# A change to a kernel

A Trainium2 kernel in raw Bass. Each change is traced through the code before it is run; then its result is given, and at the end why.

## The inputs

From the reference program:

~~~python
D_MODEL = 1024
BATCH = 1
SEQ = 256
DEPTH = 2
SSD_EXPAND = 2
SSD_INNER = SSD_EXPAND * D_MODEL
SSD_HEAD_DIM = 64
SSD_HEADS = SSD_INNER // SSD_HEAD_DIM
SSD_GROUPS = 4
SSD_STATE = 128
SSD_CONV = 5
SSD_CHUNK = 128
SSD_CONV_CH = SSD_INNER + 2 * SSD_GROUPS * SSD_STATE
DIFF_HEAD_DIM = 64
DIFF_HEADS = D_MODEL // (2 * DIFF_HEAD_DIM)
DIFF_WIDTH = DIFF_HEADS * 2 * DIFF_HEAD_DIM
Q_BLOCK = 128
ROPE_THETA = 10000.0
MEM_TOKENS = 256
CROSS_HEADS = 4
CROSS_HEAD_DIM = D_MODEL // CROSS_HEADS
CROSS_WIDTH = CROSS_HEADS * CROSS_HEAD_DIM
N_BRANCH = 3
IN_COLS = (SSD_INNER + SSD_CONV_CH + 2 * SSD_HEADS + 4 * DIFF_WIDTH
           + 2 * CROSS_WIDTH + N_BRANCH * D_MODEL)
DEEPNORM_ALPHA = (2 * DEPTH) ** 0.25
DEEPNORM_BETA = (8 * DEPTH) ** -0.25
NORM_EPS = 1e-5
N_META = 16
CONV_GROUPS = 8
CONV_GROUP_DIM = 64
D_CONV = CONV_GROUPS * CONV_GROUP_DIM
CONV_WIDTH = 3
MLA_HEADS = 8
QK_NOPE = 64
QK_ROPE = 32
V_HEAD = 64
Q_LORA = 256
KV_LORA = 128
NEG_INF = -1e30
def setup_inputs(seed=0):
    out = dict(first_inputs(seed))
    for name, value in second_inputs(seed + 1).items():
        if name != "x":
            out[name + "_2"] = value
    return out
def setup_inputs(seed=0):
    import zlib
    import numpy as np
    out = dict(_drawn_inputs(seed))
    spreads = {}
    factors = {'mem': 6.403,
     'conv_b': 8.0,
     'd_skip': 8.0,
     'ssd_norm_w': 8.0,
     'diff_lam': 8.0,
     'diff_norm_w': 8.0,
     'w_mem_kv': 6.037,
     'w_br_cross': 6.103,
     'gate_b': 8.0,
     'ln_g': 3.697,
     'ln_b': 3.611,
     'mix_b_gate_2': 8.0,
     'q_norm_g_2': 8.0,
     'kv_norm_g_2': 8.0}
    for name, (base, spread) in spreads.items():
        noise = np.random.default_rng([zlib.crc32(name.encode()), seed]).standard_normal(out[name].shape)
        drawn = base * np.exp(spread * noise) if base else spread * noise
        out[name] = __import__('jax').numpy.asarray(drawn.astype(out[name].dtype))
    for name, factor in factors.items():
        out[name] = (out[name] * factor).astype(out[name].dtype)
    return out
~~~

## The kernel

This version passes the check below. Parts that the changes do not touch are left out, as marked.

~~~python
import math
from contextlib import ExitStack
import concourse.bass as bass
from concourse import mybir
import numpy as np
F32 = mybir.dt.float32
F32R = mybir.dt.float32r
I32 = mybir.dt.int32
ACT = mybir.ActivationFunctionType
ALU = mybir.AluOpType
AXX = mybir.AxisListType.X
ds = bass.ds
P = 128
D = 1024
KT = D // P
DEPTH = 2
SEQ = 256
META = 16
TOK2 = META + SEQ
TOK_TILES = [(0, 128), (128, 128), (256, 16)]
SSD_INNER, SSD_HEADS, GROUPS, HEADS_PER_GROUP = 2048, 32, 4, 8
# ... lines 22 to 37 left out
D_FF = 2816
FT = D_FF // P
# ... lines 40 to 67 left out
PARTS = 4
# ... lines 69 to 98 left out
def constants():
# ... lines 100 to 108 left out
    def rot(first, width, n):
        m = np.zeros((n, n), np.float32)
        h = width // 2
        for s in range(first, n, width):
# ... lines 113 to 128 left out
    c[:META, K_CAUS2 + 2 * P:K_CAUS2 + TOK2] = tri[:META, :META]
# ... lines 130 to 132 left out
def build(nc, a):
    ctx = ExitStack()
    with ctx:
        def sb(name, shape, dt=F32):
            return ctx.enter_context(nc.sbuf_tensor(name, shape, dt))
        def sem(name):
            return ctx.enter_context(nc.semaphore(name))
        def overlaid(name, shape):
            at = -(-nc.sbuf_base // 32) * 32
            return sb(name, shape), nc.alloc_sbuf_tensor_at(name + "_r", shape, F32R, offset=at)
        raw = sb("raw", [P, RAW, KT, 2 * P])
        w_hi = sb("w_hi", [P, PARTS, KT, P], F32R)
# ... lines 145 to 157 stand in the diff
        pb_all = sb("pb_all", [P, DEPTH, PB_ROWS])
        pc_all = sb("pc_all", [P, DEPTH, PC_ROWS])
        w_dt = sb("w_dt", [P, DEPTH, KT, 2 * SSD_HEADS])
        w_dt_hi = sb("w_dt_hi", [P, DEPTH, KT, 2 * SSD_HEADS], F32R)
        w_dt_lo = sb("w_dt_lo", [P, DEPTH, KT, 2 * SSD_HEADS], F32R)
        dt_bias = sb("dt_bias_b", [P, DEPTH, 64])
        neg_a = sb("neg_a", [P, DEPTH, 64])
        skip_all = sb("skip_all", [P, DEPTH, SSD_HEADS])
        skip = sb("skip", [P, DEPTH, 16])
        cosT = sb("cosT", [P, SEQ])
        sinT = sb("sinT", [P, SEQ])
        lam = sb("lam", [P, DEPTH, 8])
        dt_tok = sb("dt_tok", [P, 2, 64])
        a_tok = sb("a_tok", [P, 2, 64])
        cum_tok = sb("cum_tok", [P, 2, 64])
        head_sel = sb("head_sel", [P, SSD_HEADS], F32R)
        norm_bias = sb("norm_bias", [P, KT])
        y_sq = sb("y_sq", [P, 2, SEQ])
        y_sum = sb("y_sum", [P, SEQ])
        rs_ssd = sb("rs_ssd", [P, 2, SEQ])
        stats = sb("stats", [P, 64])
        ps = [ctx.enter_context(nc.psum_tensor(f"ps{i}", [P, 512], F32)) for i in range(8)]
        def view(buf, at, n, w):
            return buf[:, at:at + n * w].rearrange("p (n w) -> p n w", w=w)
        ident = const[:, K_ID:K_ID + P]
        ones = const[:, K_ONES:K_ONES + P]
        mu, ml = const[:, K_MU:K_MU + 2 * P], const[:, K_ML:K_ML + 2 * P]
        y_ssd = view(big, 0, 16, SEQ)
        y_diff = view(big, 4096, 8, SEQ)
        y_cross = view(big, 6144, 8, SEQ)
        y_all = view(big, 0, 32, SEQ)
# ... lines 189 to 194 stand in the diff
        lat_sq = view(big, 1024 + 8 * TOK2, 3, TOK2)
        y_conv = view(big, FT * TOK2, 4, TOK2)
        y2_lo = view(big_r, FT * TOK2, 8, TOK2)
        gate1 = view(gates, 0, 24, SEQ)
        gate2 = view(gates, 0, 16, TOK2)
        raw_third = view(scratch, SCRATCH - KT * 2 * P, KT, 2 * P)
        def raw_at(slot):
            return raw_third if slot == RAW else raw[:, slot, :, :]
        def turning(Q, p):
# ... lines 204 to 209 left out
        class Cut:
            def __init__(self, at=0):
                self.at = at
            def __call__(self, n, w):
                v = view(scratch, self.at, n, w)
                self.at += n * w
                assert self.at <= SCRATCH
# ... lines 217 to 221 left out
        idle = gates[:, 0:SEQ]
        meta_tok = view(gates, 1536, 1, D)
        rows_a, rows_b, rows_c = [view(gates, 2560 + 256 * n, DEPTH, P) for n in range(3)]
        lam_in = view(gates, 3328, DEPTH, 256)
        ang, red = view(gates, 3840, 1, SEQ), view(gates, 4096, 4, SEQ)
        pos_i = gates[:, 5120:5120 + SEQ].bitcast(I32)
# ... lines 228 to 238 left out
        decay = view(big, 4096, 4, 768)
        dt_x = view(big, 4096, 8, 128)
# ... lines 241 to 268 left out
        out_tok = view(big, 0, 2, D)
# ... lines 270 to 280 left out
        gd = sem("tile_done")
        gf = [sem(f"bank_free{i}") for i in range(2)]
# ... lines 283 to 304 left out
        def _(sp):
# ... lines 306 to 397 left out
            with sp.Fori(0, DEPTH) as l:
# ... lines 399 to 404 left out
                with sp.Fori(0, 4) as i:
# ... lines 406 to 408 left out
                    sp.wait_ge(gd, l * (2 * L2_H) + i * 10 + (2 * (BASE2_H + M3_H) - 4))
                    for h in range(2):
                        for to, of, n in ((0, 0, QD), (QD, QD - ROPE // 2, ROPE // 2), (QD + ROPE // 2, NOPE, ROPE // 2)):
                            sp.dma_start(w_uq[:, :, h * P + to:h * P + to + n],
                                         wcols("w_uq_2", l, 0, 2, i * (2 * QD) + (h * QD + of), n)).then_inc(S["mla_weights"], 16)
# ... lines 414 to 431 left out
        def _(pool):
            def add_bias(NL, n):
                pool.wait_ge(S["bias_ready"], NL + 1)
                pool.wait_ge(S["x_ready"], NL * KT + KT + KT)
                for o in range(KT):
                    x = xT[:, o, TOK2 - n:TOK2]
# ... lines 438 to 463 left out
        def _(pe):
            mm = pe.matmul
            def bank(T, k):
                pe.wait_ge(gf[k % 2], T + k // 2 + 1)
            def tile(T, k, out, pairs):
                bank(T, k)
                n = len(pairs)
                for j, (w, x) in enumerate(pairs):
                    m = mm(out, w, x, start=(j == 0), stop=(j == n - 1))
                return m.then_inc(gd, 1)
            def read(T, k):
                pe.wait_ge(gf[k % 2], T + k // 2 + 2)
            def split(Q, p):
                pe.wait_ge(lo_ready, 4 * Q + p + 1 + LO_CREDIT)
            def passes(out, s, j, x, xj, first, last):
                wh, wl, xh, xl = w_hi[:, s, j, :], w_lo[:, s, j, :], x[0][:, xj, :], x[1][:, xj, :]
# ... lines 480 to 485 stand in the diff
                split(Q, p)
                out = (own or ps[k % 2])[:, 0:n]
# ... lines 488 to 497 stand in the diff
                for o in range(3):
                    split(Q, o)
                outs = (ps[0][:, 0:n], ps[1][:, 0:n], ps[6][:, 0:n])
                for j in range(KT):
                    pe.wait_ge(S["x_hi_ready"], ready + j + 1)
                    for o, out in enumerate(outs):
                        mm(out, w_hi[:, o, j, :], x[0][:, j, :], start=(j == 0), stop=False)
                    for o, out in enumerate(outs):
                        mm(out, w_lo[:, o, j, :], x[0][:, j, :], start=False, stop=False)
                    pe.wait_ge(S["x_ready"], ready + j + 1)
                    for o, out in enumerate(outs):
                        m = mm(out, w_hi[:, o, j, :], x[1][:, j, :], start=False, stop=(j == KT - 1))
                        if j == KT - 1:
                            m.then_inc(gd, 1)
# ... lines 512 to 520 left out
            def off_part(T, o, n):
                read(T, o)
                m = mm(ps[4][:, 0:n], const[:, K_MEAN:K_MEAN + P], xT[:, o, TOK2 - n:TOK2], start=False, stop=(o == KT - 1))
# ... lines 524 to 568 left out
            def turn_late():
# ... lines 570 to 572 left out
                for f in range(KT):
                    m = pe.transpose(ps[4][:, SEQ + f * META:SEQ + (f + 1) * META], meta_tok[0:META, 0, f * P:(f + 1) * P],
                                     const[0:META, K_ID:K_ID + META])
                m.then_inc(S["late_turned"], 1)
            def first_tile():
                bank(0, 0)
# ... lines 579 to 585 left out
                m.then_inc(gd, 1)
# ... lines 587 to 592 left out
            for l in range(DEPTH):
                L, LH = l * L1_Q, l * L1_H + SETUP_H
                def dt_tiles():
                    pe.wait_ge(S["dt_lo_ready"], l + 1)
                    for t in range(2):
                        out = ps[2 + t][:, 0:64]
                        for j in range(KT):
                            xh, xl = [x[:, j, META + t * P:META + (t + 1) * P] for x in (x_hi, x_lo)]
# ... lines 601 to 605 left out
                def cumulate():
                    pe.wait_ge(S["a_ready"], l + 1)
                    for d, t, parts in ((0, 0, ((tri_le, 0),)), (0, 1, ((ones, 0), (tri_le, 1))),
                                        (1, 1, ((tri_ge, 1),)), (1, 0, ((ones, 1), (tri_ge, 0)))):
                        c = slice(d * SSD_HEADS, (d + 1) * SSD_HEADS)
# ... lines 611 to 613 left out
                    fwd, bwd = slice(0, SSD_HEADS), slice(SSD_HEADS, 2 * SSD_HEADS)
# ... lines 615 to 619 left out
                for g in range(GROUPS):
                    Q, T, G = L + g * 4 + A_Q, LH + g * 8 + A_H, l * GROUPS + g
                    if g == 0:
                        if l == 0:
                            first_tile()
                        else:
                            first_three(Q, T, x1, l * KT, SEQ)
                        dt_tiles()
                    for k in range(3 if g == 0 else 0, 9):
                        if l == g == 0 and k == 3:
                            pe.wait_ge(S["rows_free"], 1)
                        proj(Q, T, k, k, x1, own=ps[5] if g == 0 and k == 3 else None)
# ... lines 632 to 645 left out
                    if g == 0:
                        for k in range(9, 9 + 1):
                            proj(Q, T, k, k, x1)
# ... lines 649 to 658 left out
                    def head_pair(p):
# ... lines 660 to 665 left out
                        for n, (d, t, w, q) in enumerate(((0, 0, slice(0, 256), slice(0, SEQ)), (0, 1, slice(256, 384), slice(P, SEQ)),
                                                          (1, 0, slice(384, 512), slice(0, P)), (1, 1, slice(512, 768), slice(0, SEQ)))):
# ... lines 668 to 675 left out
                    for j in range(HEADS_PER_GROUP):
                        if j < 7 and (g or j >= 1):
                            proj(Q, T, 9 + j, 9 + j, x1)
                        if j + 2 < HEADS_PER_GROUP:
                            spread_rows(j + 2)
                        if j % 2 == 1:
                            head_pair(j // 2)
                def square_sum():
                    pe.wait_ge(S["sq_added"], l * 16 + 16)
                    mm(ps[7][:, 0:SEQ], ones, y_sum[:, :], start=True, stop=True).then_inc(S["ssq_done"], 1)
                for i in range(4):
                    Q, T, N = L + i * 4 + B_Q, LH + i * 8 + B_H, l * 4 + i
                    def token_tile(k, p, t, x):
                        bank(T, k)
                        split(Q, p + 1)
# ... lines 691 to 697 stand in the diff
                            m = mm(out, xl, wh, start=False, stop=(j == KT - 1))
                        m.then_inc(gd, 1)
                    for k in range(4):
                        proj(Q, T, k, k, x1)
                    token_tile(4, 4, 0, x1)
                    pe.wait_ge(S["att_ready"], N + 1)
                    read(T, 2)
                    read(T, 3)
                    for n in range(4):
                        mm(ps[2 + n // 2][:, (n % 2) * SEQ:(n % 2 + 1) * SEQ], const[:, K_ROT:K_ROT + P], qk_raw[:, n, :],
                           start=True, stop=True).then_inc(S["rot_done"], 1)
                    token_tile(5, 4, 1, x1)
                    proj(Q, T, 6, 6, x1)
                    pe.wait_ge(S["cross_ready"], N + 1)
                    pe.wait_ge(S["qk_ready"], N * 4 + 4)
                    for h in range(2):
                        for c in range(2):
                            r = slice(c * DIFF_DIM, (c + 1) * DIFF_DIM)
# ... lines 716 to 719 left out
                    proj(Q, T, 7, 7, x1)
                    if i == 0:
                        square_sum()
                    for k in (8, 9):
                        proj(Q, T, k, k, mem)
# ... lines 725 to 734 left out
                    proj(Q, T, 12, 12, x1)
# ... lines 736 to 742 left out
                    proj(Q, T, 13, 13, x1)
                    proj(Q, T, 14, 14, x1)
# ... lines 745 to 757 left out
                    proj(Q, T, 15, 15, x1)
# ... lines 759 to 768 left out
                with pe.Fori(0, 4) as i:
                    Q, T = L + i * 2 + C_Q, LH + i * 3 + C_H
                    for u in range(2):
                        for o in range(2):
                            if u == 0:
                                bank(T, o)
                            split(Q, 2 * u + o)
                            for j in range(KT):
                                if j % 4 == 0:
                                    pe.wait_ge(S["y_split"], l * 8 + (2 * u + j // 4 + 1))
                                m = passes(ps[o][:, 0:SEQ], 2 * u + o, j, y1, KT * u + j, u + j == 0, u == 1 and j == KT - 1)
                            m.then_inc(gd if u else S["branch_part"], 1)
                    for b in (2, 3):
                        for o in range(2):
                            bank(T, 2 * b - 2 + o)
                            split(Q, 2 * b + o)
                            for j in range(KT):
                                if o == 0 and j % 4 == 0:
                                    pe.wait_ge(S["y_split"], l * 8 + (2 * b + j // 4 + 1))
                                m = passes(ps[o][:, 0:SEQ], (2 * b + o) % PARTS, j, y1, KT * b + j, j == 0, j == KT - 1)
# ... lines 789 to 808 stand in the diff
                    square_first(NL, n)
                    last_sums(T, NL, n)
                project_out(L + D_Q, LH + D_H, l, x1, SEQ, l * 4, heads=3)
            def feed_forward(f, Q, T, NL, x, size):
                first_three(Q, T, x, NL * KT, size)
                proj(Q, T, 3, 3, x, size, own=ps[5])
# ... lines 815 to 820 stand in the diff
                            if u == 0:
                                bank(T + FT, 2 * n + o)
                            p = 6 * n + 2 * u + o
                            split(Q + DN_Q, p)
                            if n == o == 0:
# ... lines 826 to 832 stand in the diff
                off_first(NL, size)
                square_first(NL, size)
                last_sums(T + FT, NL, size)
            for l in range(DEPTH):
                L, LH, NL = l * L2_Q + BASE2_Q, l * L2_H + BASE2_H, l * 3 + DEPTH
                size, x_kept = kept(l), x2 if kept(l) == TOK2 else x1
                feed_forward(l * 2, L, LH, NL, x2, TOK2)
                Q, T = L + M1_Q, LH + M1_H
                first_three(Q, T, x2, NL * KT + KT, TOK2)
                for k in range(3, 6):
                    proj(Q, T, k, k, x2, TOK2, own=ps[5] if k == 3 else None)
# ... lines 844 to 850 left out
                for k in range(6, 16):
                    proj(Q, T, k, k, x2, TOK2)
                with pe.Fori(0, 4) as i:
# ... lines 854 to 863 left out
                    pe.wait_ge(gf[1], T + 3)
                    mm(ps[1][:, 0:2 * VH].rearrange("p (h c) -> p h c", h=2), lat[:, 2, P:2 * P], wv, start=True, stop=True)
                    m = mm(ps[1][0:META, 2 * VH:4 * VH].rearrange("p (h c) -> p h c", h=2), lat[:, 2, 2 * P:TOK2], wv,
                           start=True, stop=True)
                    m.then_inc(gd, 1)
                    proj(Q, T, 6, 0, x_kept, size)
                    proj(Q, T, 7, 1, x_kept, size)
# ... lines 871 to 874 left out
                    for h in range(2):
                        mm(ps[2 + 2 * h][:, 0:P], q_head[0:QD, h, 0:P], k_head[0:QD, h, 0:P], start=True, stop=True)
                        mm(ps[2 + 2 * h][:, P:3 * P], q_head[0:QD, h, P:2 * P], k_head[0:QD, h, 0:2 * P], start=True, stop=True)
                        mm(ps[3 + 2 * h][0:META, 0:TOK2], q_head[0:QD, h, 2 * P:TOK2], k_head[0:QD, h, :], start=True,
                           stop=True).then_inc(S["s2_done"], 1)
                    proj(Q, T, 8, 2, x_kept, size)
                    proj(Q, T, 9, 3, x_kept, size)
                    for h in range(2):
# ... lines 883 to 887 left out
                        for kt, at, n in ((0, 2 * P, P), (1, TOK2 + P, P), (2, 2 * TOK2 - P, META)):
                            m = pe.transpose(b[0:n, at:at + META], p_h2[0:META, h, kt * P:kt * P + n], const[0:META, K_ID:K_ID + META])
# ... lines 890 to 893 left out
                    for h in range(2):
                        r, c = slice(h * VH, (h + 1) * VH), slice(h * VH, (h + 1) * VH)
# ... lines 896 to 898 left out
                        m = mm(ps[2][r, 2 * P:TOK2], v2_tok[0:META, 2, c], pT[0:META, h, 2 * TOK2 - P:2 * TOK2 - P + META],
                               start=False, stop=True, skip_group_check=True)
                    m.then_inc(S["pv2_done"], 1)
                for i in range(2):
                    Q, T = L + i + M4_Q, LH + i * 4 + M4_H
                    pe.wait_ge(S["mla_ready"], l * 4 + 4)
                    for k in range(8):
                        p, b = 2 * (k // 4) + k % 2, k // 2 % 2
                        if i == 0 and k < 2:
                            bank(T, k)
# ... lines 909 to 912 left out
                        proj(Q, T, k, p, [y[:, :, TOK2 - size:TOK2] for y in y2], size, 4 * b, 4, own=m4_bank[k % 4])
# ... lines 914 to 922 left out
        def _(act):
# ... lines 924 to 927 left out
            def done(T, k):
                act.wait_ge(gd, T * 2 + k + 1)
            turned_layers = 0
            def split(Q, p):
                slot = slot_of(Q, p)
                if p % 2 == 0:
                    if turning(Q, p):
                        act.wait_ge(wr[slot], RAW_COUNT[2 * Q + p // 2] * UNIT_INC)
                    else:
                        act.wait_ge(wr[slot], (Q + p // PARTS) * UNIT_INC + (1 - RAW_LESS * turned_layers) * UNIT_INC)
                copy(w_hi[:, p % PARTS, :, :], raw_at(slot)[:, :, (p % 2) * P:(p % 2 + 1) * P]).then_inc(hi_ready, 1)
# ... lines 939 to 943 left out
            def first_squares(NL, b_col, params, n):
                copy(norm_bias[:, :], params[:, ds(b_col, KT)]).then_inc(S["bias_ready"], 1)
                c = slice(TOK2 - n, TOK2)
                for h in range(2):
                    act.wait_ge(S["centred"], NL * 2 + h + 1)
                    t = slice(2 * h, 2 * h + 2)
                    fn(squares[:, t, 0:n], xT[:, t, c], ACT.Square).then_inc(S["sq_ready"], 1)
            def square(T, o, n):
                act.wait_ge(gf[o % 2], T + o // 2 + 2)
                fn(squares[:, o, 0:n], xT[:, o, TOK2 - n:TOK2], ACT.Square).then_inc(S["sq_ready"], 1)
            def layer_norm(NL, eps, n, last_split, final=False):
# ... lines 955 to 962 left out
                for o in range(KT):
                    act.wait_ge(S["ln_scaled"], NL * KT + o + 1)
                    fn(x_hi[:, o, c], xT[:, o, c], ACT.Identity, bias=norm_bias[:, o:o + 1]).then_inc(S["x_hi_ready"], 1)
# ... lines 966 to 974 left out
            def x_first(b):
                act.wait_ge(S["x_turned"], b + 1)
                copy(x_hi[:, 2 * b:2 * b + 2, META:TOK2], pair(x_banks[b])).then_inc(S["x_hi_ready"], 2)
# ... lines 978 to 1003 left out
            def x_copy(b):
                act.wait_ge(S["x_ready"], KT)
                copy(xT[:, 2 * b:2 * b + 2, META:TOK2], pair(x_banks[b])).then_inc(S["xT_ready"], 1)
            def late_copies():
# ... lines 1008 to 1012 left out
                copy(x_hi[:, :, 0:META], meta).then_inc(S["late_free"], 1)
# ... lines 1014 to 1016 left out
            for l in range(DEPTH):
                L, LH = l * L1_Q, l * L1_H + SETUP_H
                turned_layers = l + 1
                for g in range(GROUPS):
# ... lines 1021 to 1029 left out
                    for j in range(6):
                        done(T, j)
                        bank = {2: ps[6], 3: ps[5]}.get(j, ps[j % 2]) if g == 0 else ps[j % 2]
                        copy(conv_in[:, j, 2:2 + SEQ], bank[:, 0:SEQ]).then_inc(gf[j % 2], 1)
                        act.drain()
                        first = g * 4 + j if j < 4 else g + 16 + 4 * (j - 4)
                        fn(xbc[:, j, :], conv_in[:, j, 0:SEQ], ACT.Identity, scale=taps[:, ds(l * PA_ROWS + first, 1)],
                           bias=pb_[:, ds(l * PB_ROWS + first + PB_CONVB, 1)]).then_inc(S["first_tap"], 1)
# ... lines 1038 to 1050 left out
                    def z_tile(j):
# ... lines 1052 to 1055 left out
                        fn((z_t if j < 2 else xbc_t)[:, j % 2, :], ps[j % 2][:, 0:SEQ], ACT.Tanh, scale=0.5).then_inc(gf[j % 2], 1)
# ... lines 1057 to 1070 left out
                    def decays(j):
# ... lines 1072 to 1079 left out
                        fn(decay[:, j % 4, :], expo[:, j % 2, :], ACT.Exp, scale=-1.0).then_inc(S["decay_ready"], 1)
                    def gate(j):
                        done(T, 10 + j)
                        fn(gate1[:, ds(g * 6 + j, 1), :].rearrange("p a s -> p (a s)"), ps[j % 2][:, 0:SEQ], ACT.Tanh, scale=0.5,
                           bias=pb_[:, ds(l * PB_ROWS + g * 6 + (PB_GATE + j), 1)]).then_inc(gf[j % 2], 1)
# ... lines 1085 to 1105 left out
                def y_first(c):
                    copy(y_hi[:, 4 * c:4 * c + 4, :], y_all[:, 4 * c:4 * c + 4, :]).then_inc(S["y_hi_ready"], 1)
                for i in range(4):
                    Q, T, N = L + i * 4 + B_Q, LH + i * 8 + B_H, l * 4 + i
                    def evac(k, out, scale=1.0):
                        done(T, k)
                        copy(out, ps[k % 2][:, 0:SEQ], scale).then_inc(gf[k % 2], 1)
# ... lines 1113 to 1152 left out
                    for e in range(2):
                        done(T, 12 + e)
                        fn(dg[:, e, :], ps[e][:, 0:SEQ], ACT.Tanh, scale=0.5).then_inc(S["dg_tanh"], 1)
# ... lines 1156 to 1162 left out
                    fn(cg_t[:, 0, :], ps[0][:, 0:SEQ], ACT.Tanh, scale=0.5).then_inc(S["cg_tanh"], 1)
# ... lines 1164 to 1171 left out
                    fn(cg_t[:, 1, :], ps[1][:, 0:SEQ], ACT.Tanh, scale=0.5).then_inc(S["cg_tanh"], 1)
# ... lines 1173 to 1182 left out
                for i in range(4):
# ... lines 1184 to 1195 left out
                    copy(x_hi[:, ds(i * 2, 2), META:TOK2], m_sum).then_inc(S["merged_hi"], 1)
# ... lines 1197 to 1206 left out
            def feed_forward(f, Q, T, NL, b_col, size, final=False):
                def hidden_hi(i, j):
                    act.wait_ge(gf[j], T + i * 2 + 3)
                    copy(h_hi[:, ds(i * 2 + j, 1), 0:size].rearrange("p a s -> p (a s)"), ff_h[:, j, 0:size]).then_inc(S["h_hi_ready"], 1)
                for j in range(2):
                    done(T, j)
                    fn(ff_t[:, j, 0:size], ps[j][:, 0:size], ACT.Tanh, scale=0.5).then_inc(S["ff_tanh"], 1)
# ... lines 1214 to 1219 left out
                with act.Fori(1, FT // 2) as i:
                    for j in range(2):
                        done(T + i * 2, j)
                        fn(ff_t[:, j, 0:size], ps[j][:, 0:size], ACT.Tanh, scale=0.5).then_inc(S["ff_tanh"], 1)
# ... lines 1224 to 1244 left out
            for l in range(DEPTH):
# ... lines 1246 to 1249 left out
                def evac(T, k, out, scale=1.0, m=P, bank=None):
                    done(T, k)
                    copy(out, (bank or ps[k % 2])[0:m, 0:TOK2], scale).then_inc(gf[k % 2], 1)
# ... lines 1253 to 1270 left out
                for i in range(4):
                    Q, T, N = L + i + M3_Q, LH + i * 5 + M3_H, l * 4 + i
                    def gate(j):
                        done(T, 6 + j)
                        fn(gate2[:, i * 4 + j, 0:size], ps[j % 2][:, 0:size], ACT.Tanh, scale=0.5,
                           bias=pc_[:, ds(row + i * 4 + (PC_GATE + j), 1)]).then_inc(gf[j % 2], 1)
                    for h in range(2):
                        done(T, h)
                        copy(q_head[0:QD, h, :], ps[h][0:QD, 0:TOK2], MLA_SCALE)
                        copy(q_rot[NOPE:QD, h, :], ps[h][QD:P, 0:TOK2], MLA_SCALE).then_inc(gf[h], 1)
# ... lines 1281 to 1283 left out
                    copy(v2_tok[:, 0, :], ps[0][:, 0:2 * VH]).then_inc(gf[0], 1)
                    done(T, 5)
                    copy(v2_tok[:, 1, :], ps[1][:, 0:2 * VH])
                    copy(v2_tok[0:META, 2, :], ps[1][0:META, 2 * VH:4 * VH]).then_inc(gf[1], 1)
# ... lines 1288 to 1290 left out
                    for h in range(2):
# ... lines 1292 to 1295 left out
                        fn(p_h2[0:META, h, :], s_m2[0:META, h, :], ACT.Exp, bias=stats[0:META, 34 + 3 * h:35 + 3 * h],
                           accum_out=stats[0:META, 40 + 3 * h:41 + 3 * h]).then_inc(S["p2_ready"], 1)
                    for h in range(2):
# ... lines 1299 to 1301 left out
                        copy(pT[0:META, h, 2 * TOK2 - P:2 * TOK2 - P + META],
                             ps[6 + h][0:META, 2 * TOK2 - P:2 * TOK2 - P + META]).then_inc(S["p2T_ready"], 1)
# ... lines 1304 to 1310 left out
                    copy(y2_hi[:, ds(i + 4, 1), :].rearrange("p a s -> p (a s)"), ps[2][:, 0:TOK2]).then_inc(S["mla_hi"], 1)
                    split(Q, 7)
                for q in range(4):
# ... lines 1314 to 1317 left out
                    copy(x_hi[:, 2 * q:2 * q + 2, TOK2 - size:TOK2], m_sum2[:, :, 0:size]).then_inc(S["merged_hi"], 1)
# ... lines 1319 to 1332 left out
            for o in range(KT):
                act.wait_ge(S["ln_scaled"], (4 * DEPTH - 1) * KT + o + 1)
                fn(xT[:, o, META:TOK2], xT[:, o, META:TOK2], ACT.Identity, bias=norm_bias[:, o:o + 1]).then_inc(S["x_out"], 1)
# ... lines 1336 to 1338 left out
        def _(v):
            tt, ts, stt = v.tensor_tensor, v.tensor_scalar, v.scalar_tensor_tensor
            taps, pb_, pc_ = [t[:, :, :].rearrange("p l n -> p (l n)") for t in (pa_all, pb_all, pc_all)]
            def done(T, k):
                v.wait_ge(gd, T * 2 + k + 1)
            def read(T, k):
                v.wait_ge(gf[k % 2], T + k // 2 + 2)
            hh_f, conv_f, mla_f = h_hi.bitcast(F32), y2_hi[:, 0:4, :].bitcast(F32), y2_hi[:, 4:8, :].bitcast(F32)
            xh_f, wh_f = x_hi[:, :, :].bitcast(F32), w_hi[:, :, :, :].bitcast(F32)
# ... lines 1348 to 1351 left out
            def split(Q, p):
                v.wait_ge(hi_ready, 4 * Q + p + 1)
                tt(w_lo[:, p % PARTS, :, :], raw_at(slot_of(Q, p))[:, :, (p % 2) * P:(p % 2 + 1) * P], wh_f[:, p % PARTS, :, :],
                   ALU.subtract).then_inc(lo_ready, 1)
            for s in (gf[0], gf[1], S["att_ready"], S["cross_ready"], S["mla_ready"]):
# ... lines 1357 to 1367 left out
            for c in (C1, C2, C3):
                v.drain()
                stt(an, red[:, 3, :], -c, an, ALU.mult, ALU.add)
# ... lines 1371 to 1374 left out
            stt(red[:, 1, :], an, math.pi / 2, red[:, 2, :], ALU.add, ALU.add)
            v.drain()
            ts(red[:, 1, :], red[:, 1, :], PI_DOWN, -PI_DOWN, ALU.min, ALU.max).then_inc(S["angles_ready"], 1)
            def pair(bank):
                return bank[:, :].rearrange("p (f s) -> p f s", f=2)
            for b in range(4):
                v.wait_ge(S["mem_hi_ready"], b + 1)
                t = slice(2 * b, 2 * b + 2)
                tt(mem_lo[:, t, :], pair(mem_banks[b]), mem_hi[:, t, :].bitcast(F32), ALU.subtract).then_inc(S["mem_ready"], 1)
            def x_rest(b):
                v.wait_ge(S["x_hi_ready"], 2 * b + 2)
                t = slice(2 * b, 2 * b + 2)
                tt(x_lo[:, t, META:TOK2], pair(x_banks[b]), xh_f[:, t, META:TOK2], ALU.subtract).then_inc(S["x_ready"], 2)
# ... lines 1388 to 1390 left out
            for p in range(PARTS):
# ... lines 1392 to 1405 left out
                    v.memset(lam[:, l, 1:2], 0.5 * (1.0 - LAMBDA_INIT[l]))
                v.drain()
                for l in range(DEPTH):
                    tt(lam[:, l, 0:1], lam[:, l, 2:3], stats[:, 4 + 2 * l:5 + 2 * l], ALU.subtract)
            def meta_rest():
                v.wait_ge(S["late_free"], 1)
                tt(x_lo[:, :, 0:META], xT[:, :, 0:META], xh_f[:, :, 0:META], ALU.subtract)
            dt_weights(0)
            lam_products()
            def sum_tile(T, NL, o, scale, n, third=None):
# ... lines 1416 to 1426 stand in the diff
                tt(x_sum[:, :, 0:n], xT[:, 0:2, c], xT[:, 2:4, c], ALU.add)
                v.drain()
                tt(x_sum[:, 0, 0:n], x_sum[:, 0, 0:n], x_sum[:, 1, 0:n], ALU.add).then_inc(S["x_summed"], 1)
            def centre(NL, scale, n):
                c = slice(TOK2 - n, TOK2)
                v.wait_ge(S["mean_done"], NL + 1)
                t = xT[:, SUB:KT, c]
                stt(t, t, scale, wide(ps[2][:, 0:n], KT - SUB), ALU.mult, ALU.subtract)
                for h in range(2):
                    t = xT[:, 2 * h:2 * h + 2, c]
                    tt(t, t, wide(ps[2][:, 0:n], 2), ALU.subtract).then_inc(S["centred"], 1)
                v.drain()
            def sum_squares(NL, n):
                c = slice(TOK2 - n, TOK2)
                v.drain()
                tt(off_sum[:, 0:n], xT[:, 4, c], xT[:, 5, c], ALU.add).then_inc(S["off_summed"], 1)
# ... lines 1443 to 1449 left out
            def layer_norm(NL, g_col, b_col, params, n, last_split, final=False):
                c = slice(TOK2 - n, TOK2)
                def less_offset(o):
                    t = xT[:, o:o + 2, c]
                    tt(t, t, wide(ps[4][:, 0:n], 2), ALU.subtract)
                def scaled(o):
                    stt(xT[:, o, c], xT[:, o, c], params[:, ds(g_col + o, 1)], rstd[:, 0:n], ALU.mult,
                        ALU.mult).then_inc(S["ln_scaled"], 1)
                def lower(o):
                    v.wait_ge(S["x_hi_ready"], NL * KT + KT + o + 1)
                    stt(x_lo[:, o, c], xT[:, o, c], params[:, ds(b_col + o, 1)], xh_f[:, o, c], ALU.add,
# ... lines 1461 to 1498 left out
            for l in range(DEPTH):
                L, LH = l * L1_Q, l * L1_H + SETUP_H
                def dt_exponent():
# ... lines 1502 to 1506 left out
                    stt(dt_x[:, 1, :], dt_x[:, 0, :], -1.0, dt_x[:, 0, :], ALU.mult, ALU.min).then_inc(S["dt_pre"], 1)
# ... lines 1508 to 1535 left out
                for g in range(GROUPS):
                    Q, T, G = L + g * 4 + A_Q, LH + g * 8 + A_H, l * GROUPS + g
                    def conv(j):
                        first = g * 4 + j if j < 4 else g + 16 + 4 * (j - 4)
# ... lines 1540 to 1547 left out
                    def conv_silu(j):
                        v.wait_ge(S["conv_tanh"], G * 6 + j + 1)
                        stt(xbc[:, j, :], xbc_t[:, j % 2, :], 1.0, xbc[:, j, :], ALU.add, ALU.mult).then_inc(S["conv_ready"], 1)
# ... lines 1551 to 1570 left out
                    for t in range(2):
                        v.wait_ge(S["xs_turned"], G * 2 + t + 1)
                        for d in range(2):
                            first = d * SSD_HEADS + g * HEADS_PER_GROUP
# ... lines 1575 to 1615 left out
                def y_rest(c):
                    v.wait_ge(S["y_hi_ready"], l * 8 + c + 1)
                    t = slice(4 * c, 4 * c + 4)
                    tt(y_lo[:, t, :], y_all[:, t, :], y_hi[:, t, :].bitcast(F32), ALU.subtract).then_inc(S["y_split"], 1)
# ... lines 1620 to 1622 left out
                for i in range(4):
# ... lines 1624 to 1663 left out
                    def silu_gate(k, e, t_buf, out, ready):
                        v.wait_ge(S[ready], N * 2 + e + 1)
                        stt(out[:, e, :], t_buf[:, e, :], 1.0, ps[k % 2][:, 0:SEQ], ALU.add, ALU.mult).then_inc(gf[k % 2], 1)
# ... lines 1667 to 1700 left out
                    stt(flat(y_cross[:, ds(i * 2, 2), :]), ps[4][:, :], 0.5, flat(cg_s), ALU.mult, ALU.mult).then_inc(S["cross_ready"], 1)
# ... lines 1702 to 1705 left out
                for i in range(4):
# ... lines 1707 to 1713 left out
                    for b in range(3):
                        for o in range(2):
                            done(T, 2 * b + o)
                            stt(part[:, 2 * b + o, :], flat(gate1[:, ds(i * 2 + b * KT + o, 1), :]), 1.0, ps[o][:, 0:SEQ],
                                ALU.add, ALU.mult).then_inc(gf[o], 1)
# ... lines 1719 to 1727 left out
                    tt(x_lo[:, ds(i * 2, 2), META:TOK2], m_sum, xh_f[:, ds(i * 2, 2), META:TOK2], ALU.subtract).then_inc(S["merged_ready"], 1)
# ... lines 1729 to 1739 left out
            def feed_forward(f, Q, T, NL, g_col, b_col, size, final=False):
                def gated(i, j):
                    v.wait_ge(S["ff_tanh"], f * FT + i * 2 + j + 1)
                    stt(ff_g[:, j, 0:size], ff_t[:, j, 0:size], 1.0, ps[j][:, 0:size], ALU.add, ALU.mult).then_inc(gf[j], 1)
                def product(i, j, up):
                    done(T + i * 2, 2 + j)
                    tt(ff_h[:, j, 0:size], ff_g[:, j, 0:size], up[:, 0:size], ALU.mult).then_inc(gf[j], 1)
                def hidden_lo(i, j):
                    v.wait_ge(S["h_hi_ready"], f * FT + i * 2 + j + 1)
# ... lines 1749 to 1785 left out
            for l in range(DEPTH):
# ... lines 1787 to 1826 left out
                for k in range(4):
                    read(T, 8 + k)
                    done(T, 12 + k)
                    tt(cu[:, k, 2:2 + TOK2], c_in[:, k, :], ps[k % 2][:, 0:TOK2], ALU.mult).then_inc(gf[k % 2], 1)
# ... lines 1831 to 1834 left out
                for i in range(4):
# ... lines 1836 to 1854 left out
                    for h in range(2):
# ... lines 1856 to 1862 left out
                        ts(p_h2[0:META, h, :], p_h2[0:META, h, :], stats[0:META, w + 2:w + 3], None, ALU.mult).then_inc(S["p2_norm"], 1)
# ... lines 1864 to 1868 left out
                    tt(flat(y2_lo[:, ds(i + 4, 1), :]), ps[2][:, 0:TOK2], flat(mla_f[:, ds(i, 1), :]), ALU.subtract).then_inc(S["mla_ready"], 1)
                    split(Q, 7)
                def merged_rest(q):
# ... lines 1872 to 1874 left out
                    tt(x_lo[:, t, c], m_sum2[:, :, 0:size], xh_f[:, t, c], ALU.subtract).then_inc(S["merged_ready"], 1)
                for q in range(4):
                    Q, T = L + q // 2 + M4_Q, LH + q // 2 * 4 + M4_H
                    v.drain()
                    for n in range(4):
# ... lines 1880 to 1883 left out
                        stt(part2[:, n, 0:size], gate2[:, b * KT + 2 * q + o, 0:size], 1.0, m4_bank[n][:, 0:size], ALU.add,
                            ALU.mult).then_inc(gf[o], 1)
# ... lines 1886 to 1926 left out
~~~

## The check

Each version is built for the chip and then run in the instruction-level simulator with its race detector on. The run must end, and the outputs must be finite and agree with the reference within bounds. A version can fail by a data race, a semaphore race, a deadlock, NaN or inf, wrong values, a read of memory that it has not written, or a refusal by the build. The simulator fills memory that was never written with NaN and refuses most reads of bytes that still belong to an earlier tile.

## Change 1, to the kernel above

~~~diff
--- before.py
+++ after.py
@@ -145,13 +145,16 @@
         w_lo = sb("w_lo", [P, PARTS, KT, P], F32R)
         const = sb("const", [P, K_COLS])
         xT = sb("xT", [P, KT, TOK2])
-        x_hi = sb("x_hi", [P, KT, TOK2], F32R)
-        x_lo = sb("x_lo", [P, KT, TOK2], F32R)
+        x_both = sb("x_both", [P, 2, KT, TOK2], F32R)
+        x_hi, x_lo = x_both[:, 0, :, :], x_both[:, 1, :, :]
         mem_hi = sb("mem_hi", [P, KT, SEQ], F32R)
         mem_lo = sb("mem_lo", [P, KT, SEQ], F32R)
+        gates_at = -(-nc.sbuf_base // 32) * 32
         gates, gates_r = overlaid("gates", [P, 6144])
         big_at = -(-nc.sbuf_base // 32) * 32
         big, big_r = overlaid("big", [P, 8192])
+        assert big_at == gates_at + 4 * 6144
+        gates_big = nc.alloc_sbuf_tensor_at("gates_big", [P, 2, 6144], F32R, offset=gates_at)
         cum_rows = nc.alloc_sbuf_tensor_at("cum_rows", [P, 2 * SEQ], F32R, offset=big_at + 4 * 7168)
         scratch, scratch_r = overlaid("scratch", [P, SCRATCH])
         pa_all = sb("pa_all", [P, DEPTH, PA_ROWS])
@@ -189,6 +192,7 @@
         y_lo = view(big_r, 0, 32, SEQ)
         y_hi = view(scratch_r, 0, 32, SEQ)
         h_hi, h_lo = view(big_r, 0, FT, TOK2), view(gates_r, 0, FT, TOK2)
+        h_both = gates_big[:, :, 0:FT * TOK2].rearrange("p h (k s) -> p h k s", s=TOK2)
         w_uq = view(big, 0, 2, 2 * P)
         w_ukv = view(big, 4 * P, 1, 2 * P)
         y2_hi = view(big_r, 1024, 8, TOK2)
@@ -480,6 +484,15 @@
                 mm(out, wh, xh, start=first, stop=False)
                 mm(out, wh, xl, start=False, stop=False)
                 return mm(out, wl, xh, start=False, stop=last)
+            def wide_passes(out, s, j, x, xj, first, last):
+                mm(out[:, 0:2 * SEQ].rearrange("p (h s) -> p h s", h=2), w_hi[:, s, j, :], x[2][:, :, xj, :], start=first, stop=False)
+                return mm(out[:, 0:SEQ], w_lo[:, s, j, :], x[0][:, xj, :], start=False, stop=last)
+            def wide_proj(Q, T, k, p, x):
+                bank(T, k)
+                split(Q, p)
+                for j in range(KT):
+                    m = wide_passes(ps[k % 2], p % PARTS, j, x, j, j == 0, j == KT - 1)
+                return m.then_inc(gd, 1)
             def proj(Q, T, k, p, x, n=SEQ, j0=0, nk=KT, own=None):
                 if own is None:
                     bank(T, k)
@@ -488,10 +501,10 @@
                 for j in range(j0, j0 + nk):
                     m = passes(out, p % PARTS, j, x, j, j == j0, j == j0 + nk - 1)
                 return m.then_inc(gd, 1)
-            x1 = (x_hi[:, :, META:TOK2], x_lo[:, :, META:TOK2])
+            x1 = (x_hi[:, :, META:TOK2], x_lo[:, :, META:TOK2], x_both[:, :, :, META:TOK2])
             x2 = (x_hi, x_lo)
             mem = (mem_hi, mem_lo)
-            y1, y2, hidden = (y_hi, y_lo), (y2_hi, y2_lo), (h_hi, h_lo)
+            y1, y2 = (y_hi, y_lo), (y2_hi, y2_lo)
             def first_three(Q, T, x, ready, n):
                 for o in range(2):
                     bank(T, o)
@@ -691,7 +704,7 @@
                         out = ps[k % 2][:, 0:SEQ].rearrange("p (a c) -> p a c", a=2)
                         s = p % PARTS
                         for j in range(KT):
-                            xh, xl = [v[:, j, t * P:(t + 1) * P] for v in x]
+                            xh, xl = [v[:, j, t * P:(t + 1) * P] for v in x[0:2]]
                             wh, wl = w_hi[:, s:s + 2, j, :], w_lo[:, s:s + 2, j, :]
                             mm(out, xh, wh, start=(j == 0), stop=False)
                             mm(out, xh, wl, start=False, stop=False)
@@ -789,20 +802,25 @@
                             m.then_inc(gd, 1)
                 def project_out(Q, T, NL, x, n, merged, other_bank=0, heads=2):
                     pe.wait_ge(S["merged_ready"], merged + 3)
-                    outs = [(ps[0], ps[1], ps[6])[o][:, 0:n] for o in range(heads)]
+                    both = n == SEQ
+                    outs = [(ps[0], ps[1], ps[6])[o] if both else (ps[0], ps[1], ps[6])[o][:, 0:n] for o in range(heads)]
+                    some = wide_passes if both else passes
                     for o, out in enumerate(outs):
                         if o < 2:
                             bank(T - other_bank, o)
                         split(Q, o)
                         for j in range(KT - 2):
-                            passes(out, o, j, x, j, j == 0, False)
+                            some(out, o, j, x, j, j == 0, False)
                     pe.wait_ge(S["merged_ready"], merged + 4)
                     for o, out in enumerate(outs):
                         for j in range(KT - 2, KT):
-                            m = passes(out, o, j, x, j, False, j == KT - 1)
+                            m = some(out, o, j, x, j, False, j == KT - 1)
                         m.then_inc(gd, 1)
                     for o in range(heads, KT):
-                        proj(Q, T, o, o, x, n)
+                        if both:
+                            wide_proj(Q, T, o, o, x)
+                        else:
+                            proj(Q, T, o, o, x, n)
                         if o == 4:
                             mean_tiles(NL, n)
                     off_first(NL, n)
@@ -815,6 +833,8 @@
                 with pe.Fori(0, FT // 2 - 1) as i:
                     for k in range(4):
                         proj(Q + i + 1, T + i * 2 + 2, k, k, x, size)
+                hidden = [h[:, :, 0:size] for h in (h_hi, h_lo)] + [h_both[:, :, :, 0:size]]
+                down, to = (wide_passes, 2 * SEQ) if size == SEQ else (passes, size)
                 for n in range(4):
                     for u in range(3):
                         for o in range(2):
@@ -826,7 +846,7 @@
                                 pe.wait_ge(S["h_ready"], f * FT + 8 * u + DOWN_KT[u])
                             for j in range(DOWN_KT[u]):
                                 k = 8 * u + j
-                                m = passes(ps[o][:, 0:size], p % PARTS, j, [h[:, :, 0:size] for h in hidden], k, k == 0, k == FT - 1)
+                                m = down(ps[o][:, 0:to], p % PARTS, j, hidden, k, k == 0, k == FT - 1)
                             m.then_inc(S["down_part"] if u < 2 else gd, 1)
                         if n == 2 and u == 0:
                             mean_tiles(NL, size)
@@ -1416,11 +1436,16 @@
                 if o == 0:
                     v.wait_ge(S["x_full"], NL + 1)
                 done(T, o)
-                c, p = slice(TOK2 - n, TOK2), (third if third and o == 2 else ps[o % 2])[:, 0:n]
+                c, of = slice(TOK2 - n, TOK2), third if third and o == 2 else ps[o % 2]
+                p = of[:, 0:n]
                 if o < SUB:
-                    stt(xT[:, o, c], xT[:, o, c], scale, p, ALU.mult, ALU.add).then_inc(gf[o % 2], 1)
+                    m = stt(xT[:, o, c], xT[:, o, c], scale, p, ALU.mult, ALU.add)
                 else:
-                    tt(xT[:, o, c], xT[:, o, c], p, ALU.add).then_inc(gf[o % 2], 1)
+                    m = tt(xT[:, o, c], xT[:, o, c], p, ALU.add)
+                if n == SEQ:
+                    v.drain()
+                    m = tt(xT[:, o, c], xT[:, o, c], of[:, SEQ:2 * SEQ], ALU.add)
+                m.then_inc(gf[o % 2], 1)
             def sum_first(NL, n):
                 c = slice(TOK2 - n, TOK2)
                 v.drain()
~~~

### Trace

1. The hunks, in order.
   - Allocation: `x_hi`, `x_lo` become halves of `x_both` `[P,2,KT,TOK2]`. `gates_big` `[P,2,6144]` F32R is placed at `gates_at`, over `gates` and part of `big`, with an assert.
   - `h_both`: view of `gates_big`, `[P,2,22,272]`.
   - `wide_passes`, `wide_proj`: two matmuls per k-tile, 512 and 256 columns, in `ps[k % 2]`; waits `gf`, `lo_ready`; increments `gd`.
   - `x1` gains a third member; the outer `hidden` goes.
   - `token_tile`: `x[0:2]`.
   - `project_out`: wide form when `n == SEQ`, banks `ps[0]`, `ps[1]`, `ps[6]`.
   - `feed_forward` (PE): local `hidden`, `down`, `to`.
   - `sum_tile` (Vector): second add of `of[:, SEQ:2 * SEQ]`; the `gf` increment moves to the last add.

2. Allocation. `x_hi` and `x_lo` were 8·272·4 = 8704 bytes each per partition; `x_both` is 17408, so there is no growth. Could the slices lack a method that the tensor had? Printed uses include `x_hi[:, o, c]`, `x_hi[:, ds(i * 2, 2), META:TOK2]` and `x_hi[:, :, :].bitcast(F32)`. Slicing, `ds` and `bitcast` are already applied to access patterns elsewhere (`gate1[:, ds(...), :]`, `h_hi.bitcast(F32)`). These close.

3. `gates_at` uses the same rounding as `at` in `overlaid`, with nothing allocated between, so it is the start of `gates`. `gates` takes 6144·4 = 24576 bytes, a multiple of 32, so `big_at = gates_at + 24576` and the assert holds, given that the `_r` alias does not advance `sbuf_base`. If it did, `cum_rows` through `big_at` would still be well placed, but the assert would fire. `alloc_sbuf_tensor_at` takes an explicit offset, and its aliases would waste 24 and 32 KiB here if they consumed stack space. That reading is unlikely, and its internals are not printed.

4. `gates_big` spans 12288 elements, and `gates` plus `big` is 14336, so it stays inside. Half 0 is the bytes of `gates_r`, half 1 the first 6144 elements of `big_r`. FT·TOK2 = 22·272 = 5984 ≤ 6144. Half 0 is therefore `h_lo` and half 1 is `h_hi`, the reverse of `x_both`. Does the reversal break the product?

5. For `x1`, columns 0:256 hold wh·xh plus wl·xh, and 256:512 hold wh·xl. For the hidden state, columns 0:256 hold wh·h_lo, then wl·`x[0]` = wl·h_hi is added, and 256:512 hold wh·h_hi. In both cases the sum of halves is wh·hi + wh·lo + wl·hi, the three products of `passes`. The reversal closes at the addition.

6. Operand shape. `x[2][:, :, xj, :]` is `[P,2,256]`, steps 2176 and 1; the hidden one has steps 6144 and 1. The partition comes from dim 0 only and 6144 fits the 16-bit step named by the Trainium skill's SBUF page. The moving operand is 512 columns and the output 512 fp32, exactly one 2 KiB bank; both are at the limit, not over it. `rearrange` of 512 contiguous columns with h=2 gives the same `[P,2,256]`.

7. Accumulation bits. At j=0 the wide matmul has `start=True`, which clears the whole bank's bits and sets all 512 columns. The w_lo matmul adds to 0:256. At j=1..6 both add; at j=7 the last stops. The Trainium skill's PSUM page says `last_mm` has no effect on hardware, so a stop that names only 0:256 loses no value. Could a builder or simulator group check object to columns 256:512 never receiving a stop? `skip_group_check=True` in the MLA code shows that some check exists. Its region rule is not printed. The w_lo matmul lies inside the open region and starts nothing. Some uncertainty remains.

8. `project_out`, layer 1: o=0,1,2 use separate banks, six k-tiles each, then two more each after `merged + 4`. No group shares a bank, so no start clears another's bits. o=3..7 go through `wide_proj`, with `bank(T,k)` before the overwrite and `split(Q,o)` before weights. The one `gd` increment per tile is kept, so 8 tiles count as before.

9. The second half of `ps[6]` is a new write. Can an earlier reader still be there? The write follows `merged_ready`, which follows Vector's merging of branch outputs, itself after the attention stages. Later, `first_three` overwrites `ps[6]` for o=2: it waits `x_hi_ready` for the norm, produced after `ln_scaled`, hence after all of `sum_tile` on Vector. That orders the new half-bank read.

10. `feed_forward`: `size == SEQ` selects the wide form. At n=0, u=0, o=0, k=0 starts `ps[0]`; u=1 continues with k=8..15; u=2 runs 16..21 and stops at 21. `down_part` and `gd` increments stay on the last matmul. o=1 does the same in `ps[1]`. `bank(T + FT, 2 * n + o)` precedes the restart, and `h_ready` precedes the reads. With `TOK2`, `passes` gets `ps[o][:, 0:272]` and only members 0 and 1, as before.

11. Who writes the bytes of `h_both`? `hidden_hi` copies to `h_hi[..., 0:size]` and `hidden_lo`, its writing line left out, fills `h_lo`. Both go under `big_r` and `gates_r`; nothing writes under the name `gates_big`. By address the 256 read columns of each k-tile are written and ordered by `h_ready`. A tracker keyed by tensor name would see an unwritten source, or miss the F32R producer. The kernel does use address overlays such as `cum_rows` and `big`/`big_r`, though no printed read crosses names like this one. The rule is not printed; simulated memory is bytes, which favours acceptance.

12. `x_both[:, 1]` by `x1[2]`: `x_lo` columns META:TOK2 are written by `tt(x_lo[:, ds(i * 2, 2), META:TOK2], ...)` with `merged_ready`, after `x_hi` was written (its F32 view is read there). For j=0..5 the wait is `merged + 3`, for j=6,7 `merged + 4`. The first wide matmul needs lo as well as hi, and both are covered.

13. Other printed consumers of a three-member `x1`: `first_three`, `passes` index 0 and 1; `token_tile` slices 0:2; `dt_tiles` builds its own pair. `mem` has two members and goes to `proj` and `token_tile`. In phase two the last layer's project call is left out; `x_kept` is `x1` exactly when `size == SEQ`, the natural argument.

14. `sum_tile` at n=SEQ: `done(T, o)`, the first instruction writes xT with half 0, `v.drain()`, then `tt` adds half 1 and increments `gf`. Is the same-engine read-after-write ordered? The explicit drain between is the idle point. Each instruction has one PSUM input. For o=0 and 1 it reads `ps[0]`, `ps[1]`; for o=2 `third` when passed, so `of` is the full bank. SUB tiles scale only once, since the second add carries no scale. The residual is right.

15. Count: one `gf` increment per tile as before. `square` (Scalar) and `off_part` (PE) wait on it before reading xT, so they see the complete value. PE cannot reopen the bank before the second read has ended. No collision results.

16. Does every `sum_tile` with n=SEQ have a wide producer? Norms number 8: layer-1 outputs by `project_out` (2), and phase two's three per layer, two by down projections and one by `project_out`. Both producers switch on the same SEQ test, so no unwritten second half is read.

17. Weighing: values, bank limits, semaphore counts and the drain all close. The riskiest access is the read of `h_both` under a fresh name; by address it is closed by `h_ready` after writes to `h_hi` and `h_lo`. Next is the partial-width stop. Either could only be a refusal by an unseen check. The forecast is a pass.

Verdict before the run: it passes the check (chance of passing: 73 in 100).

### Result

The version read memory that it had not written, or went out of bounds.

~~~text
RuntimeError: Attempt to read data for sbuf tensor gates_big_51 (id: 18) accessed memory that's potentially conflicting with
  - gates_r_49 (line 142, 
~~~

## Trying a fix

Step 11 names this fault: `gates_big_51` (id 18), read through `h_both`, meets bytes that `h_lo` wrote as `gates_r_49`, allocated at line 142 in `overlaid`; the message is cut there. `h_hi` under `big_r` has the same slip. Writers and readers need one tensor, so both become slices of `h_both`.

~~~diff
--- before.py
+++ after.py
@@ -192,6 +192,6 @@
         y_lo = view(big_r, 0, 32, SEQ)
         y_hi = view(scratch_r, 0, 32, SEQ)
-        h_hi, h_lo = view(big_r, 0, FT, TOK2), view(gates_r, 0, FT, TOK2)
         h_both = gates_big[:, :, 0:FT * TOK2].rearrange("p h (k s) -> p h k s", s=TOK2)
+        h_hi, h_lo = h_both[:, 1, :, :], h_both[:, 0, :, :]
         w_uq = view(big, 0, 2, 2 * P)
         w_ukv = view(big, 4 * P, 1, 2 * P)
~~~

Every hidden write and read now goes through `gates_big`, at the same addresses as before: half 1 is `h_hi`, half 0 is `h_lo`. Semaphores and space totals stay. The risks are a check that covers the whole span between the two halves, including the 160 unused elements or columns 256 to 271, and a second fault in the wide accumulation or the sums that the refused read hid. A pass is likelier than not. Chance of passing: 77 in 100.

The patched version passed the check.

The run confirms that one tensor name for the hidden writes and reads ends the refusal, and it bears out the accumulation and the sums; the patched version was not run on a chip. The patch only quiets the check: addresses, instructions and waits are as before, and nothing of the change is given up. "Every hidden write and read" takes in the left-out write of `hidden_lo`, which is likely made through `h_lo`. The words "bytes that `h_lo` wrote" rest on that line too.

## Why change 1 failed

The deciding rule is that in the simulator most reads, these matmuls' among them, must use the tensor that last wrote the bytes. It comes from the message and the stated check, not from a skill page, and the patched run agrees with it. Before the change, `hidden = (h_hi, h_lo)` gave the matmuls `h_hi`, the view that `hidden_hi` writes, and `h_lo`, whose write is left out, so no printed read of the hidden state crossed names.

For a chip, the printed addresses and the `h_ready` wait before the reads indicate the same data either way; only the checker objects. Chip behaviour was not run.

The trace in hindsight. Step 11 went wrong in its weighing. It saw that a tracker keyed by name would object, then assumed "simulated memory is bytes, which favours acceptance". Its sentence "The rule is not printed" is false: the check itself says that the simulator refuses most reads of bytes that still belong to an earlier tile, which was enough to forecast this refusal. Step 17 repeated the error by closing the access "by address" and calling any objection a refusal by an unseen check.

Step 3 holds: the failing version got past the assert and reached the refused read. Step 7's partial stop is also in the patched version, which passes.

To carry over. When a change moves a read or a write to another tensor over the same bytes, check that each read goes through the tensor that last wrote them, since for most reads equal addresses and a correct wait do not satisfy the simulator. Writing and reading through slices of one tensor does.
